# A change to a kernel

A Trainium2 kernel in raw Bass. Each change is traced through the code before it is run; then its result is given, and at the end why.

## The inputs

From the reference program:

~~~python
D_MODEL = 1024
BATCH = 1
SEQ = 256
DEPTH = 2
EPS = 1e-6
A_GROUPS = 4
A_GROUP_DIM = 128
A_CHUNK = 128
A_WIDTH = A_GROUPS * A_GROUP_DIM
B_WINDOWS = (2, 4, 8, 16)
B_GROUPS = 4
B_GROUP_DIM = 128
B_WIDTH = B_GROUPS * B_GROUP_DIM
C_HEADS = 8
C_HEAD = 64
C_WIDTH = C_HEADS * C_HEAD
C_DECAY_LORA = 64
C_AAA_LORA = 64
C_GATE_LORA = 128
C_LORA = C_DECAY_LORA + C_AAA_LORA + C_GATE_LORA
C_PROJ = 3 * C_WIDTH + C_LORA
C_GN_EPS = 64e-5
D_HEADS = 8
D_HEAD = 64
D_WIDTH = D_HEADS * D_HEAD
D_GROUPS = 2
D_STATE = 128
D_CONV = 4
D_CHUNK = 128
D_CONV_DIM = D_WIDTH + 2 * D_GROUPS * D_STATE
N_BRANCH = 4
BRANCH_WIDTH = 512
IN_SPLITS = (2 * A_WIDTH, B_WIDTH, C_PROJ, D_WIDTH, D_CONV_DIM, D_HEADS, N_BRANCH * D_MODEL)
IN_DIM = sum(IN_SPLITS)
D_FF = 3584
N_EXPERTS = 8
TOP_K = 2
N_DENSE = (DEPTH + 1) // 2
N_MOE = DEPTH // 2
kernel_name = 'hybrid_gated_4mixer_moe_trunk'
F32 = jnp.float32
~~~

The reference program's inputs, by name, type and shape:

~~~text
x: float32 [1, 256, 1024]
norm_mix_g: float32 [2, 1024]
w_in: float32 [2, 1024, 8968]
a_ln_g: float32 [2, 512]
a_ln_b: float32 [2, 512]
a_w_s: float32 [2, 4, 128, 128]
a_b_s: float32 [2, 4, 128]
b_w_pool: float32 [2, 4, 128, 128]
b_scale: float32 [2, 512]
c_mix: float32 [2, 1792]
c_w0: float32 [2, 512]
c_w2: float32 [2, 64, 512]
c_a0: float32 [2, 512]
c_a2: float32 [2, 64, 512]
c_g2: float32 [2, 128, 512]
c_k_k: float32 [2, 512]
c_k_a: float32 [2, 512]
c_r_k: float32 [2, 8, 64]
c_ln_g: float32 [2, 512]
c_ln_b: float32 [2, 512]
d_conv_w: float32 [2, 4, 1024]
d_conv_b: float32 [2, 1024]
d_dt_bias: float32 [2, 8]
d_a_log: float32 [2, 8]
d_skip: float32 [2, 8]
d_norm_g: float32 [2, 512]
w_branch: float32 [2, 4, 512, 1024]
w_out: float32 [2, 1024, 1024]
norm_ffn_g: float32 [2, 1024]
ffn_w_gate: float32 [1, 1024, 3584]
ffn_w_up: float32 [1, 1024, 3584]
ffn_w_down: float32 [1, 3584, 1024]
moe_router: float32 [1, 1024, 8]
moe_w_gate: float32 [1, 8, 1024, 3584]
moe_w_up: float32 [1, 8, 1024, 3584]
moe_w_down: float32 [1, 8, 3584, 1024]
norm_final_g: float32 [1024]
~~~

## The kernel

This version passes the check below. Parts that the changes do not touch are left out, as marked.

~~~python
from contextlib import ExitStack
import concourse.bass as bass
from concourse import mybir
F32 = mybir.dt.float32
F32R = mybir.dt.float32r
ALU = mybir.AluOpType
ACT = mybir.ActivationFunctionType
AX_X = mybir.AxisListType.X
P = 128
T = 256
D = 1024
DT = D // P
L = 2
NCH = T // P
FF = 3584
FT = FF // P
E = 8
# ... lines 18 to 21 left out
CAP = 96
BLK = 16
CW = BLK * P
RING = 6
# ... lines 26 to 32 left out
NS = 11
N_SLOTS = 5
# ... lines 35 to 37 left out
N_MERGE = 3 * STEPS
# ... lines 39 to 47 left out
N_LATE = N_MERGE + N_OUT
N_MIX = NZ + N_LATE
N_GU = FT
N_DOWN = DT * FT // BLK
GROUPS = FF // 512
N_FFN = N_GU + N_DOWN
FFN0 = N_MIX
MIX1 = N_MIX + N_FFN
MOE0 = MIX1 + N_MIX
# ... lines 57 to 113 left out
    for stage, bank in uses:
# ... lines 115 to 118 left out
M_PLAN, M_TOTAL = bank_plan(M_USES)
# ... lines 120 to 124 left out
G_PLAN, G_TOTAL = bank_plan(G_USES)
def trunk(nc, x_in, stream, pp_in, cc_in, sw_in, rep_in, out):
    with ExitStack() as ctx:
        def sb(name, shape):
            return ctx.enter_context(nc.sbuf_tensor(name, shape, F32))
        def sem(name):
            return ctx.enter_context(nc.semaphore(name))
# ... lines 132 to 145 left out
        small = sb("small", [P, 256])
        arena_at = -(-nc.sbuf_base // 32) * 32
        arena = sb("arena", [P, 31336])
        def part(name, at, shape):
            return nc.alloc_sbuf_tensor_at(name, [P] + shape, F32R, offset=arena_at + 4 * at)
        ring_low = nc.alloc_sbuf_tensor_at("ring_low", [P, RING, CW], F32R, offset=ring_at)
        gbank = [ctx.enter_context(nc.psum_tensor(f"g{i}", [P, 512], F32)) for i in range(4)]
        mbank = [ctx.enter_context(nc.psum_tensor(f"m{i}", [P, 512], F32)) for i in range(4)]
        def area(at, n):
            return arena[:, at:at + n]
        def tiles(at, n, w=T):
            return area(at, n * w).rearrange("p (n t) -> p n t", n=n)
        def const(name, n=P):
            return cc[:, CC[name]:CC[name] + n]
        def par(l, name, j=0, rows=P):
# ... lines 161 to 165 left out
        ident, ones, heads = const("ident"), const("ones"), const("heads")
# ... lines 167 to 222 left out
        mg_high = part("mg_high", 15976, [DT, T])
# ... lines 224 to 227 left out
        gu = tiles(4096, FT)
        sil = tiles(11264, 7)
        sil2 = area(11264, 1024).rearrange("p (i f) -> p i f", i=2)
        gu_high = part("gu_high", 4096, [FT, T])
        gu_low = part("gu_low", 15976, [FT, T])
        w_high = part("w_high", 23144, [2, CW])
        gu_tmp = area(13056, T)
        crow = tiles(20072, E)
        xg = tiles(18024, DT)
        moe_tmp = area(16000, 512)
# ... lines 238 to 257 stand in the diff
        landed = [sem(f"landed{i}") for i in range(RING)]
        chunks_used = sem("chunks_used")
        g_drained = [sem(f"g_drained{i}") for i in range(4)]
        m_filled = [sem(f"m_filled{i}") for i in range(4)]
# ... lines 262 to 274 left out
        high_ready = sem("high_ready")
        low_ready = sem("low_ready")
# ... lines 277 to 283 left out
        S = {n: sem(n) for n in (
            "conv_done conv_silu dt_raw dt_exp cs_ready seg_ready seg_exp "
            "mt_ready d_endraw d_endexp xde_ready er_ready csc_ready yd_ready ydsq "
            "v_stats v_std vn_ready wm_ready ya_ready pooled zc_mixed lora_ready "
# ... lines 288 to 294 stand in the diff
            eng.wait_ge(m_filled[bank], l * M_TOTAL[bank] + n)
        def m_free(eng, l, stage):
            bank, n = M_PLAN[stage]
            if l * M_TOTAL[bank] + n > 1:
                eng.wait_ge(m_drained[bank], l * M_TOTAL[bank] + n - 1)
        def m_done(eng, l, stage):
            bank, n = M_PLAN[stage]
            eng.wait_ge(m_drained[bank], l * M_TOTAL[bank] + n)
        def g_free(eng, l, unit):
            bank, n = G_PLAN[unit]
            if l * G_TOTAL[bank] + n > 1:
                eng.wait_ge(g_drained[bank], l * G_TOTAL[bank] + n - 1)
        def g_done(eng, l, unit):
            bank, n = G_PLAN[unit]
            eng.wait_ge(g_drained[bank], l * G_TOTAL[bank] + n)
# ... lines 310 to 334 left out
        def half_free(eng, l, m, b):
            at = 2 * (l * N_LATE + m) + b - N_SLOTS
# ... lines 337 to 352 left out
        block = ctx.enter_context(nc.Block())
        @block.sync
        def _(sp):
            first = CC["ident"]
# ... lines 357 to 385 left out
        def _(pe):
            pe.wait_ge(consts_in, 16)
            def mm(o, a, b, start=True, stop=True):
                return pe.matmul(o, a, b, start=start, stop=stop, skip_group_check=True)
            def three(o, high, low, x_high, x_low, start, stop):
                mm(o, high, x_high, start, False)
                mm(o, high, x_low, False, False)
                return mm(o, low, x_high, False, stop)
# ... lines 394 to 416 left out
            def turn(l, stage, parts):
# ... lines 418 to 421 left out
            def project(l, lo, hi):
                for n in range(lo, hi):
                    name, i = Z_UNITS[n]
                    slot = (chunk0(l) + n) % RING
                    split = 1 <= n <= NS
                    if split:
                        pe.wait_ge(low_ready, l * (NS + N_FFN) + n)
                        low = ring_low[:, slot, :].rearrange("p (b m) -> p b m", b=BLK)
                        high = w_high[:, n % 2, :].rearrange("p (b m) -> p b m", b=BLK)
                    else:
                        w = chunk(chunk0(l) + n)
                    if name == "v":
# ... lines 434 to 436 left out
                        wl = ring_low[:, slot, :].rearrange("p (k f) -> p k f", k=4)
                        wh = w_high[:, n % 2, :].rearrange("p (k f) -> p k f", k=4)
# ... lines 439 to 677 left out
            def merge_quarters(l, lo, hi):
                for n in range(lo, hi):
                    (step, unit), part = MERGE_CHUNKS[n // 4], n % 4
                    half, quarter = part // 2, part % 2
                    wh, wl = halves(l, n // 4, half)
# ... lines 683 to 699 left out
            def merge(l):
                merge_quarters(l, SIDE_END, 12 * STEPS)
                for i, b in ((0, 0), (1, 0), (0, 1), (1, 1), (2, 0), (2, 1), (3, 0), (3, 1)):
                    wh, wl = halves(l, N_MERGE + i, b)
                    if b == 0:
                        g_free(pe, l, ("out", i))
                    for j in range(2):
                        for k in range(4):
                            kt = 4 * b + k
# ... lines 709 to 737 left out
            def tokens(i):
                for c in range(NCH):
                    bank, n = G_PLAN[("out", 2 * i + c)]
# ... lines 741 to 752 left out
            def ffn_split():
                low = [ring_low[:, i, :].rearrange("p (b m) -> p b m", b=BLK) for i in range(RING)]
                high = [w_high[:, i, :].rearrange("p (b m) -> p b m", b=BLK) for i in range(2)]
# ... lines 756 to 792 left out
            def expert_chunk(e, n):
                slot = (N_CHUNKS + n) % RING
                pe.wait_ge(landed[slot], e * (16 * N_FFN // RING) + 16 * ((N_CHUNKS + n) // RING + 1))
                return ring[:, slot, :]
            def overflowed(e):
                done = e * (2 * GROUPS + 4) + (FT + 4)
                for n in range(N_GU):
# ... lines 800 to 803 left out
                    for k in range(4):
                        for j in range(4):
                            last = mm(gbank[2 * up + j // 2][:, (j % 2) * T:(j % 2 + 1) * T], w[:, k, j, :], h[:, 4 * half_k + k, :],
                                      half_k == 0 and k == 0 and j % 2 == 0, half_k == 1 and k == 3)
                    last.then_inc(chunks_used, 1)
                pe.wait_ge(ffn_drained, done + 2 * GROUPS)
                for k in range(FT):
                    if k % 2 == 0:
                        w = expert_chunk(e, N_GU + k // 2).rearrange("p (b m) -> p b m", b=BLK)
                    for d in range(DT):
                        last = mm(mbank[d // 2][:, (d % 2) * T:(d % 2 + 1) * T], w[:, (k % 2) * DT + d, :], gu[:, k, :],
# ... lines 815 to 837 stand in the diff
                        k = 2 * i + j
                        o = bank[i % 2][:, j * T:(j + 1) * T]
                        mm(o, ytok_high[:, k * P:(k + 1) * P], back, True, False)
# ... lines 841 to 904 stand in the diff
                pe.wait_ge(S["chosen_ready"], 1)
                mm(mbank[1][:, 16:24], const("incl_up"), chosen[:, 0, :], True, True)
                mm(mbank[1][:, 24:32], ones[:, 0:P], chosen[:, 0, :], False, False)
                mm(mbank[1][:, 24:32], const("incl_up"), chosen[:, 1, :], False, True)
# ... lines 909 to 917 stand in the diff
                    pe.transpose(mbank[0][0:E, c * P:(c + 1) * P], place_tok[:, c, 0:E], ident)
                    last = pe.transpose(mbank[1][0:E, c * P:(c + 1) * P], comb_tok[:, c, 0:E], ident)
                last.then_inc(S["rows_turned"], 1)
# ... lines 921 to 923 left out
                for e in range(E):
                    last = mm(gbank[e // 2][:, (e % 2) * T:(e % 2 + 1) * T], ident[0:E, e:e + 1].to_broadcast([E, P]), routeT[:, 0, :])
# ... lines 926 to 928 left out
            for l in range(L):
# ... lines 930 to 965 left out
        def _(act):
# ... lines 967 to 981 left out
            def evacuate(l, units):
                for unit in units:
                    name, i = unit
                    act.wait_ge(chunks_used, unit_chunk(l, unit) + 1)
                    src = gb(unit)[:, :]
# ... lines 987 to 1149 left out
            def z_high(l, n):
                c = chunk0(l) + n
                act.wait_ge(landed[c % RING], 16 * (c // RING + 1))
                if l and n <= 2:
                    act.wait_ge(chunks_used, chunk0(l))
                A(w_high[:, n % 2, :], ring[:, c % RING, :], ACT.Copy).then_inc(high_ready, 1)
            def split_h(n):
                for i in range(4):
                    act.wait_ge(h_ready, DT * n + 2 * i + 2)
                    A(h_high[:, 2 * i:2 * i + 2, :], h[:, 2 * i:2 * i + 2, :], ACT.Copy).then_inc(S["h_split_high"], 1)
            def high(n):
                slot = (FFN0 + n) % RING
                act.wait_ge(landed[slot], 16 * ((FFN0 + n) // RING + 1))
                A(w_high[:, n % 2, :], ring[:, slot, :], ACT.Copy).then_inc(high_ready, 1)
            def dense():
                for s in range(FT):
                    act.wait_ge(chunks_used, FFN0 + s + 1)
                    if s >= 7:
                        act.wait_ge(ffn_drained, s - 6)
                    A(sil[:, s % 7, :], gbank[s % 4][:, 0:T], ACT.Silu).then_inc(silu_done, 1)
                    high(s + 2)
# ... lines 1171 to 1179 stand in the diff
                    A(ytok_high[:, i * 512:(i + 1) * 512], mbank[2 + i][0:CAP, :], ACT.Copy).then_inc(S["y_ready"], 1)
            def moe_high(n):
                slot = (MOE0 + n) % RING
# ... lines 1183 to 1224 stand in the diff
            def overflowed(e):
                for g in range(GROUPS):
                    act.wait_ge(chunks_used, e * N_FFN + (N_CHUNKS + 4 * g + 2))
                    for i in range(2):
                        A(sil2[:, i, :], gbank[i][:, :], ACT.Silu).then_inc(silu_done, 1)
            for l in range(L):
                norm(lambda i: act.wait_ge(ffn_drained, FT + i + 1) if l else act.wait_ge(x_loaded[i], 16), lambda: filled(act, l, "norm1"),
# ... lines 1232 to 1235 left out
                for n in range(10):
                    act.wait_ge(chunks_used, chunk0(l) + n + 1)
# ... lines 1238 to 1332 left out
        def _(dve):
# ... lines 1334 to 1471 left out
            def mixer_c(l):
# ... lines 1473 to 1478 left out
                q.step(V.tensor_copy(spread.rearrange("p (h m) -> p h m", h=H), along(ident[0:H, 0:H], 64)), S["spread_ready"])
# ... lines 1480 to 1552 left out
                for c in range(NCH):
# ... lines 1554 to 1569 left out
                    for lv in range(LEVELS):
                        z_lows(l, SIDE_AT[f"z{lv}{c}"][1] // 2 + 3)
                        off = cc[:, CC["off"] + lv * P:CC["off"] + (lv + 1) * P]
                        for g in range(2):
                            four = slice(4 * g, 4 * g + 4)
                            filled(dve, l, f"t{g}{lv}{c}")
                            src = mb(f"t{g}{lv}{c}")[:, :].rearrange("p (i t) -> p i t", i=4)
# ... lines 1577 to 1645 left out
            def products(l, lo, hi):
                for n in range(2 * STEPS):
                    step, i = n // 2, n % 2
                    if lo < 4 * MERGE_CHUNKS.index((step, 2)) + 4 <= hi:
# ... lines 1650 to 1662 left out
                        else:
                            dve.wait_ge(merged, 2 * STEPS * l + n)
                            q.add(TT(mg[n % 4], sg_of(step, i).rearrange("p (j t) -> p j t", j=2), mg[n % 4], ALU.add), merged)
                            if i == 1:
                                for p in (n % 4 - 1, n % 4):
                                    dve.wait_ge(S["mg_high_ready"], 4 * l + p + 1)
                                    TT(mg_low[p][:, :, :], mg[p], mg_high[:, 2 * p:2 * p + 2, :], ALU.subtract).then_inc(S["mg_low_ready"], 1)
            def merge(l):
                products(l, SIDE_END, 12 * STEPS)
                z_lows(l, 2 * N_LATE)
                for i in range(N_OUT):
                    unit = ("out", i)
                    dve.wait_ge(chunks_used, unit_chunk(l, unit) + 1)
                    x2 = x[:, 2 * i:2 * i + 2, :]
                    q.add(TT(x2, gb(unit)[:, :].rearrange("p (j t) -> p j t", j=2), x2, ALU.add), g_drained[G_PLAN[unit][0]])
                    if l == 1:
                        g_done(dve, l, unit)
                        for k in (2 * i, 2 * i + 1):
# ... lines 1681 to 1689 stand in the diff
                dve.wait_ge(high_ready, l * (NS + N_FFN) + n)
                slot = (chunk0(l) + n) % RING
                TT(ring_low[:, slot, :], ring[:, slot, :], w_high[:, n % 2, :], ALU.subtract).then_inc(low_ready, 1)
            def split_h(n, i):
                dve.wait_ge(S["h_split_high"], 4 * n + i + 1)
                two = slice(2 * i, 2 * i + 2)
                TT(h_low[i // 2][:, 2 * (i % 2):2 * (i % 2) + 2, :], h[:, two, :], h_high[:, two, :], ALU.subtract).then_inc(S["h_split"], 1)
            def low(n):
                dve.wait_ge(high_ready, NS + n + 1)
                slot = (FFN0 + n) % RING
                TT(ring_low[:, slot, :], ring[:, slot, :], w_high[:, n % 2, :], ALU.subtract).then_inc(low_ready, 1)
            def dense():
                for n in range(FT):
                    low(n + 1)
# ... lines 1704 to 1706 left out
                    TT(gu_tmp, gbank[n % 4][:, T:2 * T], sil[:, n % 7, :], ALU.mult).then_inc(S["gu_part"], 1)
                    dve.wait_ge(S["gu_part"], n * 2 + 1)
                    V.tensor_copy(gu_high[:, n, :], gu_tmp).then_inc(S["gu_part"], 1)
# ... lines 1710 to 1713 left out
                for i in range(4):
                    if i < 3:
                        dve.wait_ge(ffn_pair, i + 1)
                    else:
                        dve.wait_ge(chunks_used, FFN0 + N_FFN)
                    x2 = x[:, 2 * i:2 * i + 2, :]
                    TT(x2, mbank[i][:, :].rearrange("p (j t) -> p j t", j=2), x2, ALU.add).then_inc(ffn_drained, 1)
                dve.wait_ge(ffn_drained, FT + 4)
            def overflowed(e):
                done = e * (2 * GROUPS + 4) + (FT + 4)
                for g in range(GROUPS):
                    dve.wait_ge(chunks_used, e * N_FFN + (N_CHUNKS + 4 * g + 4))
                    for i in range(2):
                        dve.wait_ge(silu_done, e * (2 * GROUPS) + (FT + 2 * g + i + 1))
                        TT(gu[:, 4 * g + 2 * i:4 * g + 2 * i + 2, :], gbank[2 + i][:, :].rearrange("p (j t) -> p j t", j=2),
                           sil2[:, i, :].rearrange("p (j t) -> p j t", j=2), ALU.mult).then_inc(ffn_drained, 1)
                dve.wait_ge(chunks_used, e * N_FFN + (N_CHUNKS + N_FFN))
                m2 = moe_tmp.rearrange("p (j t) -> p j t", j=2)
                for i in range(4):
                    x2 = x[:, 2 * i:2 * i + 2, :]
                    dve.wait_ge(S["b_done"], e * 4 + (i + 1))
# ... lines 1735 to 1806 stand in the diff
                    V.memset(mbank[i][0:CAP, :], 0.0).then_inc(S["zeroed"], 1)
                q.add(V.memset(small[:, 82:118], 0.0), v_seq)
                q.step(V.memset(restart, 1.0))
                q.step(V.memset(restart[:, 0:16:8], 0.0))
                merge(1)
                m_done(dve, 1, "norm2")
                q.step(V.reciprocal(tok_scale, tok_rms), S["scale_ready"])
                dve.wait_ge(m_filled[1], L * M_TOTAL[1] + 1)
                flat2 = lambda i: rt[:, 16 * i:16 * i + 16]
                r3 = lambda i: flat2(i).rearrange("p (c e) -> p c e", c=NCH)
                v1, v2, dd = small[:, 32:34], small[:, 34:36], small[:, 36:38]
                p1, p2_ = small[:, 40:42], small[:, 42:44]
                logits = mbank[1][:, 0:16].rearrange("p (c e) -> p c e", c=NCH)
                def pick(lg, top, first):
                    q.step(V.tensor_reduce(top, lg, AX_X, ALU.max))
                    q.step(TT(r3(4), lg, along(top, E), ALU.is_equal))
                    q.step(V.tensor_tensor_scan(flat2(5), restart, flat2(4), 0.0, ALU.mult, ALU.add))
                    q.step(V.scalar_tensor_tensor(flat2(first), flat2(5), 1.0, flat2(4), ALU.is_equal, ALU.mult))
# ... lines 1825 to 1828 left out
                q.step(TT(dd, v1, v2, ALU.subtract))
                q.step(TT(dd, dd, tok_scale, ALU.mult), S["logits_top"])
                for c in range(NCH):
# ... lines 1832 to 1838 stand in the diff
                for c in range(NCH):
                    htok_lows(1, c)
                dve.wait_ge(S["probs"], 1)
                q.add(TT(r3(4), r3(1), along(p1, E), ALU.mult), v_seq)
                q.step(TT(r3(5), r3(2), along(p2_, E), ALU.mult))
                q.step(TT(comb_tok[:, :, 0:E], r3(4), r3(5), ALU.add), S["comb_ready"])
                V.memset(back.bitcast(F32), 0.0).then_inc(S["back_ready"], 1)
            def htok_lows(i, c):
                dve.wait_ge(S["htok_high_ready"], 2 * i + c + 1)
                two = slice(i * 512, (i + 1) * 512)
                V.scalar_tensor_tensor(htok_low[:, c, two], gbank[2 * i + c][:, :], tok_scale[:, c:c + 1], htok_high[:, c, two],
                                       ALU.mult, ALU.subtract).then_inc(S["htok_low_ready"], 1)
            def again():
                own = Count(dve, S["rows_ready"])
                for c in range(NCH):
                    own.step(V.tensor_scalar(rstd[:, c * P:(c + 1) * P], ident, tok_scale[:, c:c + 1], None, ALU.mult))
# ... lines 1855 to 1903 left out
def kernel(x, norm_mix_g, w_in, a_ln_g, a_ln_b, a_w_s, a_b_s, b_w_pool, b_scale, c_mix, c_w0, c_w2, c_a0, c_a2, c_g2,
# ... lines 1905 to 1940 left out
    for l in range(L):
        put = {"norm_mix": cols(f(norm_mix_g)[l]), "norm_ffn": cols(f(norm_ffn_g)[l]), "mix": cols(f(c_mix)[l]), "w0": cols(f(c_w0)[l]),
# ... lines 1943 to 1952 left out
    for l in range(L):
        put = {"w_s": f(a_w_s)[l].transpose(2, 0, 1).reshape(P, 512), "pool": f(b_w_pool)[l].transpose(1, 0, 2).reshape(P, 512),
# ... lines 1955 to 1966 left out
    put = {"ident": i == j, "ones": np.ones((P, T)), "heads": i // 64 == j // 64, "strict_up": i < j, "incl_up": i <= j,
# ... lines 1968 to 1972 left out
           "slots": np.tile(np.arange(CAP), (P, 1)), "slot": np.arange(P)[:, None]}
# ... lines 1974 to 1988 left out
~~~

## The check

Each version is built for the chip and then run in the instruction-level simulator with its race detector on. The run must end, and the outputs must be finite and agree with the reference within bounds. A version can fail by a data race, a semaphore race, a deadlock, NaN or inf, wrong values, a read of memory that it has not written, or a refusal by the build. The simulator fills memory that was never written with NaN and refuses most reads of bytes that still belong to an earlier tile.

## Change 1, to the kernel above

~~~diff
--- before.py
+++ after.py
@@ -238,20 +238,20 @@
         routeT = area(16512, 1024)[0:E].rearrange("p (i t) -> p i t", i=4)
         rt = area(17536, 256)
         htok_high = part("htok_high", 22120, [NCH, D])
-        htok_low = part("htok_low", 27776, [NCH, D])
-        hg_high = part("hg_high", 24168, [DT, CAP])
-        hg_low = part("hg_low", 27000, [DT, CAP])
-        we_high = [part(f"we_high{i}", at, [CW]) for i, at in enumerate((0, CW, 24936))]
+        htok_low = part("htok_low", 27752, [NCH, D])
+        hg_high = part("hg_high", 26216, [DT, 2 * CAP])
+        hg_low = part("hg_low", 29800, [DT, 2 * CAP])
+        we_high = [part(f"we_high{i}", at, [CW]) for i, at in enumerate((0, CW, 24168))]
         eu_high = part("eu_high", 4096, [FT, CAP])
         eu_low = part("eu_low", 6784, [FT, CAP])
         sil_tok = area(9472, 1024)[0:CAP].rearrange("p (b f) -> p b f", b=2)
         hid_tok = area(10496, 1024)[0:CAP].rearrange("p (b f) -> p b f", b=2)
-        put_r = part("put_r", 13952, [NCH, CAP])
+        put_r = part("put_r", 13312, [NCH, 2 * CAP])
         put = put_r[:, :, :].bitcast(F32)
         back = part("back", 14144, [T])[0:CAP, :]
         ytok_high = part("ytok_high", 14400, [D])[0:CAP, :]
         ytok_low = part("ytok_low", 11520, [D])[0:CAP, :]
-        tok_scale, tok_rms, slot_scale = small[:, 44:46], small[:, 46:48], small[0:CAP, 48:49]
+        tok_scale, tok_rms, slot_scale = small[:, 44:46], small[:, 46:48], small[0:CAP, 48:50]
         restart = small[:, 64:80]
         comb_tok = small[:, 82:100].rearrange("p (c e) -> p c e", c=NCH)
         place_tok = small[:, 100:118].rearrange("p (c e) -> p c e", c=NCH)
@@ -288,7 +288,7 @@
             "cum_ready e_ready kr_ready krsq ss_ready ss_sqrt rk_ready ab_ready x_ready "
             "s0_ready cent osq yc_ready gated b_done logits_top probs comb_ready xg_ready scale_ready chosen_ready htok_high_ready htok_low_ready slot_ready back_turned y_low_out rows_in rows_ready rows_turned crow_filled h_again "
             "out_ready counted htok_done flag_ready put_ready back_ready "
-            "by_head_ready spread_ready sr_ready vr_ready reset_ready y_high_ready y_low_ready mg_high_ready mg_low_ready hg_filled hg_high_ready hg_ready silu_tok hid_ready hid_turned eu_high_ready eu_ready y_ready zeroed back_filled back_drained h_split h_split_high gu_part").split()}
+            "by_head_ready spread_ready sr_ready vr_ready reset_ready y_high_ready y_low_ready mg_high_ready mg_low_ready hg_filled weights_filled hg_high_ready hg_ready silu_tok hid_ready hid_turned eu_high_ready eu_ready y_ready zeroed back_filled back_drained h_split h_split_high gu_part").split()}
         flag = ctx.enter_context(nc.sbuf_tensor("flag", [P, 2], mybir.dt.int32))
         def filled(eng, l, stage):
             bank, n = M_PLAN[stage]
@@ -815,23 +815,30 @@
                                   k == 0 and d % 2 == 0, k == FT - 1)
                     if k % 2:
                         last.then_inc(chunks_used, 1)
-            def gather(e):
-                for src in (htok_high, htok_low):
-                    if src is htok_low:
-                        pe.wait_ge(S["htok_low_ready"], 4)
-                    for i in range(2):
-                        for j in range(4):
-                            for c in range(NCH):
-                                k = 4 * i + j
-                                last = mm(mbank[i][:, j * CAP:(j + 1) * CAP], src[:, c, k * P:(k + 1) * P], put_r[:, c, :],
-                                          src is htok_high and j == 0 and c == 0, src is htok_low and c == 1)
-                        if src is htok_low:
-                            if i:
-                                pe.wait_ge(S["comb_ready"], 1)
-                                for c in range(NCH):
-                                    last = mm(mbank[1][0:CAP, 4 * CAP:4 * CAP + 1], put[:, c, :],
-                                              comb_tok[:, c, e:e + 1] if isinstance(e, int) else comb_tok[:, c, bass.ds(e, 1)], c == 0, c == 1)
-                            last.then_inc(S["hg_filled"], 1)
+            def gather(pair, first=False):
+                def block(src, i, j):
+                    k = 2 * i + j
+                    for c in range(NCH):
+                        last = mm(gbank[i][:, j * 2 * CAP:(j + 1) * 2 * CAP], src[:, c, k * P:(k + 1) * P], put_r[:, c, :],
+                                  src is htok_high and j == 0 and c == 0, src is htok_low and c == 1)
+                    return last
+                if first:
+                    for i in range(4):
+                        for j in range(2):
+                            block(htok_high, i, j)
+                    pe.wait_ge(S["htok_low_ready"], 4)
+                for i in range(4):
+                    for src in ((htok_low,) if first else (htok_high, htok_low)):
+                        for j in range(2):
+                            last = block(src, i, j)
+                    last.then_inc(S["hg_filled"], 1)
+                pe.wait_ge(S["comb_ready"], 1)
+                for par in range(2):
+                    for c in range(NCH):
+                        weight = comb_tok[:, c, par:par + 1] if first else comb_tok[:, c, bass.ds(pair * 2 + (2 + par), 1)]
+                        last = mm(mbank[1][0:CAP, 4 * CAP + par:4 * CAP + par + 1], put[:, c, par * CAP:(par + 1) * CAP], weight,
+                                  par == 0 and c == 0, c == 1)
+                last.then_inc(S["weights_filled"], 1)
             def give_back(lo, bank=mbank):
                 for i in (lo, lo + 1):
                     for j in range(2):
@@ -841,64 +848,79 @@
                         last = mm(o, ytok_low[:, k * P:(k + 1) * P], back, False, True)
                     last.then_inc(S["back_filled"], 1)
             def experts():
-                low = [ring_low[:, i, :].rearrange("p (k f) -> p k f", k=4) for i in range(RING)]
-                high = [we_high[i][:, :].rearrange("p (k f) -> p k f", k=4) for i in range(3)]
-                with pe.Fori(0, E) as e:
-                    groups = e * GROUPS
-                    for n in range(N_FFN):
-                        if n == 0:
-                            pe.wait_ge(S["hg_ready"], e * 2 + 2)
-                        if n < N_GU and n % 4 == 0:
-                            pe.wait_ge(S["hid_ready"], groups + max(n // 4 - 1, 0))
-                        if n >= N_GU and n % 2 == 0:
-                            pe.wait_ge(S["eu_ready"], groups + ((n - N_GU) // 2 + 1))
-                        pe.wait_ge(low_ready, e * N_FFN + (L * NS + N_FFN + n + 1))
-                        wl, wh = low[(MOE0 + n) % RING], high[n % 3]
-                        for k in range(4):
-                            if n < N_GU:
-                                bank = gbank[2 * (n // 4 % 2) + n % 4 // 2]
-                                kt = 4 * (n % 2) + k
-                                last = three(bank[0:CAP, :], hg_high[:, kt, :], hg_low[:, kt, :], wh[:, k, :], wl[:, k, :],
-                                             kt == 0, kt == DT - 1)
-                            else:
-                                kt = 2 * (n - N_GU) + k // 2
-                                last = three(mbank[2 + k % 2][0:CAP, :], eu_high[:, kt, :], eu_low[:, kt, :], wh[:, k, :], wl[:, k, :],
-                                             kt == 0, kt == FT - 1)
-                        last.then_inc(chunks_used, 1)
-                        if n == 2:
-                            pe.wait_ge(S["y_low_out"], e * 2 + 2)
-                            pe.wait_ge(S["back_ready"], e * 2 + 1)
-                            pe.wait_ge(S["slot_ready"], e + 1)
-                            give_back(0)
-                        if n == 4:
-                            pe.wait_ge(S["back_drained"], e * 4 + 2)
-                            give_back(2)
-                        if n >= 6 and (n - 6) % 4 == 0 and n <= 30:
-                            g = (n - 6) // 4
-                            pe.wait_ge(S["hid_ready"], groups + (g + 1))
-                            if g == 0:
-                                pe.wait_ge(S["back_drained"], e * 4 + 4)
-                                for c in range(NCH):
-                                    last = pe.transpose(mbank[c][0:CAP, 4 * CAP:4 * CAP + P], put[:, c, :], ident)
-                                last.then_inc(S["back_turned"], 1)
-                            elif g == 1:
-                                pe.wait_ge(S["back_ready"], e * 2 + 3)
-                            else:
-                                pe.wait_ge(S["eu_ready"], groups + (g - 1))
-                            for j in range(4):
-                                last = pe.transpose(mbank[g % 2][:, j * CAP:(j + 1) * CAP], hid_tok[:, g % 2, j * P:(j + 1) * P],
-                                                    ident[0:CAP, 0:CAP])
-                            last.then_inc(S["hid_turned"], 1)
-                        if n == 36:
-                            pe.wait_ge(S["put_ready"], e * NCH + 2 * NCH)
-                            pe.wait_ge(S["eu_ready"], groups + GROUPS)
-                            gather(e + 1)
-                pe.wait_ge(S["slot_ready"], E + 1)
-                pe.wait_ge(S["hg_ready"], 2 * E + 2)
+                with pe.Fori(0, E // 2 - 1) as pair:
+                    for par in range(2):
+                        expert(lambda n, c: pair * (2 * n) + (par * n + c), lambda n, c: pair * n + c, par)
+                        if par:
+                            gather(pair)
+                        expert_end(lambda n, c: pair * (2 * n) + (par * n + c), par)
+                for par in range(2):
+                    expert(lambda n, c: (E - 2 + par) * n + c, lambda n, c: (E // 2 - 1) * n + c, par)
+                    expert_end(lambda n, c: (E - 2 + par) * n + c, par)
                 pe.wait_ge(S["y_low_out"], 2 * E + 2)
                 pe.wait_ge(S["back_ready"], 2 * E + 1)
                 give_back(0)
                 give_back(2, gbank)
+            def expert_pass(at, n, par):
+                wl = ring_low[:, (MOE0 + n) % RING, :].rearrange("p (k f) -> p k f", k=4)
+                wh = we_high[n % 3][:, :].rearrange("p (k f) -> p k f", k=4)
+                pe.wait_ge(low_ready, at(N_FFN, L * NS + N_FFN + n + 1))
+                for k in range(4):
+                    if n < N_GU:
+                        bank = gbank[2 * (n // 4 % 2) + n % 4 // 2]
+                        kt, mine = 4 * (n % 2) + k, slice(par * CAP, (par + 1) * CAP)
+                        last = three(bank[0:CAP, :], hg_high[:, kt, mine], hg_low[:, kt, mine], wh[:, k, :], wl[:, k, :],
+                                     kt == 0, kt == DT - 1)
+                    else:
+                        kt = 2 * (n - N_GU) + k // 2
+                        last = three(mbank[2 + k % 2][0:CAP, :], eu_high[:, kt, :], eu_low[:, kt, :], wh[:, k, :], wl[:, k, :],
+                                     kt == 0, kt == FT - 1)
+                last.then_inc(chunks_used, 1)
+            LAST_PART = 37
+            def expert(at, pair_at, par):
+                for n in range(LAST_PART):
+                    if n < 2 and par == 0:
+                        pe.wait_ge(S["hg_ready"], pair_at(4, 2 * n + 2))
+                    if n == 2 and par == 0:
+                        pe.wait_ge(S["hg_ready"], pair_at(4, 4))
+                    if n < N_GU and n % 4 == 0:
+                        pe.wait_ge(S["hid_ready"], at(GROUPS, max(n // 4 - 1, 0)))
+                    if n >= N_GU and n % 2 == 0:
+                        pe.wait_ge(S["eu_ready"], at(GROUPS, (n - N_GU) // 2 + 1))
+                    expert_pass(at, n, par)
+                    if n == 2:
+                        pe.wait_ge(S["y_low_out"], at(2, 2))
+                        pe.wait_ge(S["back_ready"], at(2, 1))
+                        if par == 0:
+                            pe.wait_ge(S["slot_ready"], pair_at(1, 1))
+                        give_back(0)
+                    if n == 4:
+                        pe.wait_ge(S["back_drained"], at(4, 2))
+                        give_back(2)
+                    if n >= 6 and (n - 6) % 4 == 0 and n <= 30:
+                        g = (n - 6) // 4
+                        pe.wait_ge(S["hid_ready"], at(GROUPS, g + 1))
+                        if g == 0:
+                            pe.wait_ge(S["back_drained"], at(4, 4))
+                            for c in range(NCH):
+                                last = pe.transpose(mbank[c][0:CAP, 4 * CAP:4 * CAP + P], put[:, c, par * CAP:(par + 1) * CAP], ident)
+                            last.then_inc(S["back_turned"], 1)
+                        elif g == 1:
+                            pe.wait_ge(S["back_ready"], at(2, 3))
+                        else:
+                            pe.wait_ge(S["eu_ready"], at(GROUPS, g - 1))
+                        for j in range(4):
+                            last = pe.transpose(mbank[g % 2][:, j * CAP:(j + 1) * CAP], hid_tok[:, g % 2, j * P:(j + 1) * P],
+                                                ident[0:CAP, 0:CAP])
+                        last.then_inc(S["hid_turned"], 1)
+                if par:
+                    pe.wait_ge(S["put_ready"], pair_at(2 * NCH, 4 * NCH))
+                    pe.wait_ge(S["eu_ready"], at(GROUPS, GROUPS))
+            def expert_end(at, par):
+                for n in range(LAST_PART, N_FFN):
+                    if n >= N_GU and n % 2 == 0:
+                        pe.wait_ge(S["eu_ready"], at(GROUPS, (n - N_GU) // 2 + 1))
+                    expert_pass(at, n, par)
             def router():
                 routed(3)
                 tokens(1)
@@ -909,9 +931,9 @@
                 mm(mbank[1][:, 32:40], ones[:, 0:P], chosen[:, 0, :], False, False)
                 mm(mbank[1][:, 32:40], ones[:, 0:P], chosen[:, 1, :], False, True).then_inc(S["counted"], 1)
                 pe.wait_ge(S["flag_ready"], 1)
-                pe.wait_ge(S["put_ready"], NCH)
+                pe.wait_ge(S["put_ready"], 2 * NCH)
                 pe.wait_ge(S["htok_high_ready"], 4)
-                gather(0)
+                gather(0, True)
             def again():
                 pe.wait_ge(S["back_drained"], 4 * E + 4)
                 for c in range(NCH):
@@ -1171,9 +1193,10 @@
                 for n in range(FT + 2, N_FFN):
                     act.wait_ge(chunks_used, FFN0 + n - 1)
                     high(n)
-            def gathered():
-                for i in range(2):
-                    A(hg_high[:, 4 * i:4 * i + 4, :], mbank[i][:, 0:4 * CAP].rearrange("p (j s) -> p j s", j=4), ACT.Copy)\
+            def gathered(pair_at):
+                for i in range(4):
+                    act.wait_ge(S["hg_filled"], pair_at(4, i + 1))
+                    A(hg_high[:, 2 * i:2 * i + 2, :], gbank[i][:, 0:4 * CAP].rearrange("p (j s) -> p j s", j=2), ACT.Copy)\
                         .then_inc(S["hg_high_ready"], 1)
             def output():
                 for i in range(2):
@@ -1183,42 +1206,47 @@
                 act.wait_ge(landed[slot], 16 * ((MOE0 + n) // RING + 1))
                 act.wait_ge(chunks_used, MOE0 - N_OUT)
                 A(we_high[n][:, :], ring[:, slot, :], ACT.Copy).then_inc(high_ready, 1)
-            def expert_part(e, n, turn=0):
+            def expert_part(at, n):
                 slot = (MOE0 + n) % RING
-                act.wait_ge(landed[slot], e * (16 * N_FFN // RING) + turn * (16 * N_FFN // RING) + 16 * ((MOE0 + n) // RING + 1))
-                act.wait_ge(chunks_used, e * N_FFN + turn * N_FFN + (MOE0 + n - 2))
+                act.wait_ge(landed[slot], at(16 * N_FFN // RING, 16 * ((MOE0 + n) // RING + 1)))
+                act.wait_ge(chunks_used, at(N_FFN, MOE0 + n - 2))
                 A(we_high[n % 3][:, :], ring[:, slot, :], ACT.Copy).then_inc(high_ready, 1)
                 if n == 2:
-                    act.wait_ge(chunks_used, e * N_FFN + MOE0)
-                    act.wait_ge(S["back_filled"], e * 4)
+                    act.wait_ge(chunks_used, at(N_FFN, MOE0))
+                    act.wait_ge(S["back_filled"], at(4, 0))
                     act.wait_ge(S["zeroed"], 2)
                     output()
                 if n % 4 == 0 and 4 <= n <= N_GU:
                     g = n // 4 - 1
-                    act.wait_ge(chunks_used, e * N_FFN + (MOE0 + n - 2))
+                    act.wait_ge(chunks_used, at(N_FFN, MOE0 + n - 2))
                     A(sil_tok[:, g % 2, :], gbank[2 * (g % 2)][0:CAP, :], ACT.Silu).then_inc(S["silu_tok"], 1)
                 if n == 9:
-                    act.wait_ge(S["hid_turned"], e * GROUPS + 1)
+                    act.wait_ge(S["hid_turned"], at(GROUPS, 1))
                     for c in range(NCH):
                         A(back[:, c * P:(c + 1) * P], mbank[c][0:CAP, 4 * CAP:4 * CAP + P], ACT.Copy).then_inc(S["back_ready"], 1)
                 if n >= 9 and (n - 9) % 4 == 0 and n <= 33:
                     g = (n - 9) // 4
-                    act.wait_ge(S["hid_turned"], e * GROUPS + (g + 1))
+                    act.wait_ge(S["hid_turned"], at(GROUPS, g + 1))
                     A(eu_high[:, 4 * g:4 * g + 4, :], mbank[g % 2][:, 0:4 * CAP].rearrange("p (j s) -> p j s", j=4), ACT.Copy)\
                         .then_inc(S["eu_high_ready"], 1)
-                if n == 39:
-                    act.wait_ge(S["hg_filled"], e * 2 + 4)
-                    gathered()
             def experts():
-                act.wait_ge(S["hg_filled"], 2)
-                gathered()
-                with act.Fori(0, E - 1) as e:
+                gathered(lambda n, c: c)
+                with act.Fori(0, E // 2 - 1) as pair:
+                    for par in range(2):
+                        at = lambda n, c: pair * (2 * n) + (par * n + c)
+                        after = lambda n, c: pair * (2 * n) + (par * n + n + c)
+                        for n in range(2, N_FFN):
+                            expert_part(at, n)
+                            if par and n == 39:
+                                gathered(lambda n, c: pair * n + (n + c))
+                        for n in range(2):
+                            expert_part(after, n)
+                for e in (E - 2, E - 1):
                     for n in range(2, N_FFN):
-                        expert_part(e, n)
-                    for n in range(2):
-                        expert_part(e, n, 1)
-                for n in range(2, N_FFN):
-                    expert_part(E - 1, n)
+                        expert_part(lambda n, c: e * n + c, n)
+                    if e < E - 1:
+                        for n in range(2):
+                            expert_part(lambda n, c: (e + 1) * n + c, n)
                 act.wait_ge(chunks_used, N_CHUNKS)
                 act.wait_ge(S["back_filled"], 4 * E)
                 output()
@@ -1681,9 +1709,9 @@
                             ins = V.tensor_scalar(xg[:, k, :], x[:, k, :], par(l, "norm_ffn", k), None, ALU.mult)
                             (q.add(ins, S["xg_ready"]) if k % 2 else q.add(ins, v_seq))
                         if i in (1, 2):
-                            expert_low(0, i - 1)
-            def expert_low(e, n, turn=0):
-                dve.wait_ge(high_ready, e * N_FFN + turn * N_FFN + (L * NS + N_FFN + n + 1))
+                            expert_low(lambda n, c: c, i - 1)
+            def expert_low(at, n):
+                dve.wait_ge(high_ready, at(N_FFN, L * NS + N_FFN + n + 1))
                 slot = (MOE0 + n) % RING
                 TT(ring_low[:, slot, :], ring[:, slot, :], we_high[n % 3][:, :], ALU.subtract).then_inc(low_ready, 1)
             def z_low(l, n):
@@ -1735,72 +1763,77 @@
                     TT(m2, mbank[i][:, :].rearrange("p (j t) -> p j t", j=2), over(crow[:, e, :], 2), ALU.mult).then_inc(ffn_drained, 1)
                     dve.wait_ge(ffn_drained, done + (2 * GROUPS + i + 1))
                     TT(x2, m2, x2, ALU.add).then_inc(S["b_done"], 1)
-            def put_tokens(e):
-                for c in range(NCH):
-                    ins = V.tensor_scalar(put_r[:, c, :], const("slots", CAP), 1.0, place_tok[:, c, e:e + 1] if isinstance(e, int)
-                                          else place_tok[:, c, bass.ds(e, 1)], ALU.add, ALU.is_equal)
-                    ins.then_inc(S["put_ready"], 1)
-            def gathered():
-                for i in range(2):
-                    TT(hg_low[:, 4 * i:4 * i + 4, :], mbank[i][:, 0:4 * CAP].rearrange("p (j s) -> p j s", j=4),
-                       hg_high[:, 4 * i:4 * i + 4, :], ALU.subtract).then_inc(S["hg_ready"], 1)
-            def give_back(e, lo, bank=mbank):
+            def put_tokens(pair, first=False):
+                for par in range(2):
+                    for c in range(NCH):
+                        place = place_tok[:, c, par:par + 1] if first else place_tok[:, c, bass.ds(pair * 2 + (2 + par), 1)]
+                        ins = V.tensor_scalar(put_r[:, c, par * CAP:(par + 1) * CAP], const("slots", CAP), 1.0, place, ALU.add, ALU.is_equal)
+                        ins.then_inc(S["put_ready"], 1)
+            def gathered(pair_at):
+                for i in range(4):
+                    dve.wait_ge(S["hg_high_ready"], pair_at(4, i + 1))
+                    TT(hg_low[:, 2 * i:2 * i + 2, :], gbank[i][:, 0:4 * CAP].rearrange("p (j s) -> p j s", j=2),
+                       hg_high[:, 2 * i:2 * i + 2, :], ALU.subtract).then_inc(S["hg_ready"], 1)
+                dve.wait_ge(S["weights_filled"], pair_at(1, 1))
+                V.tensor_copy(slot_scale, mbank[1][0:CAP, 4 * CAP:4 * CAP + 2]).then_inc(S["slot_ready"], 1)
+            def give_back(at, lo, bank=mbank):
                 for i in (lo, lo + 1):
-                    dve.wait_ge(S["back_filled"], e * 4 + (i + 1))
+                    dve.wait_ge(S["back_filled"], at(4, i + 1))
                     x2 = x[:, 2 * i:2 * i + 2, :]
                     TT(x2, bank[i % 2][:, :].rearrange("p (j t) -> p j t", j=2), x2, ALU.add).then_inc(S["back_drained"], 1)
-            def weighed(e):
-                V.tensor_copy(slot_scale, mbank[1][0:CAP, 4 * CAP:4 * CAP + 1]).then_inc(S["slot_ready"], 1)
-            def expert_part(e, n, turn=0):
-                expert_low(e, n, turn)
+            def expert_part(at, pair_at, n, par):
+                expert_low(at, n)
                 if n == 2:
                     for i in range(2):
-                        dve.wait_ge(S["y_ready"], e * 2 + (i + 1))
+                        dve.wait_ge(S["y_ready"], at(2, i + 1))
                         TT(ytok_low[:, i * 512:(i + 1) * 512], mbank[2 + i][0:CAP, :], ytok_high[:, i * 512:(i + 1) * 512],
                            ALU.subtract).then_inc(S["y_low_out"], 1)
                 if n == 4:
-                    give_back(e, 0)
+                    give_back(at, 0)
                 if n == 6:
-                    give_back(e, 2)
+                    give_back(at, 2)
                 if n >= 6 and (n - 6) % 4 == 0 and n <= 30:
                     g = (n - 6) // 4
-                    dve.wait_ge(chunks_used, e * N_FFN + (MOE0 + 4 * g + 4))
-                    dve.wait_ge(S["silu_tok"], e * GROUPS + (g + 1))
-                    dve.wait_ge(S["hid_turned"], e * GROUPS + max(g - 1, 0))
-                    if g == 0:
-                        dve.wait_ge(S["slot_ready"], e + 1)
-                    V.scalar_tensor_tensor(hid_tok[:, g % 2, :], gbank[2 * (g % 2) + 1][0:CAP, :], slot_scale, sil_tok[:, g % 2, :],
+                    dve.wait_ge(chunks_used, at(N_FFN, MOE0 + 4 * g + 4))
+                    dve.wait_ge(S["silu_tok"], at(GROUPS, g + 1))
+                    dve.wait_ge(S["hid_turned"], at(GROUPS, max(g - 1, 0)))
+                    if g == 0 and par == 0:
+                        dve.wait_ge(S["slot_ready"], pair_at(1, 1))
+                    V.scalar_tensor_tensor(hid_tok[:, g % 2, :], gbank[2 * (g % 2) + 1][0:CAP, :], slot_scale[:, par:par + 1], sil_tok[:, g % 2, :],
                                            ALU.mult, ALU.mult).then_inc(S["hid_ready"], 1)
                 if n >= 10 and (n - 10) % 4 == 0 and n <= 34:
                     g = (n - 10) // 4
-                    dve.wait_ge(S["eu_high_ready"], e * GROUPS + (g + 1))
+                    dve.wait_ge(S["eu_high_ready"], at(GROUPS, g + 1))
                     TT(eu_low[:, 4 * g:4 * g + 4, :], mbank[g % 2][:, 0:4 * CAP].rearrange("p (j s) -> p j s", j=4),
                        eu_high[:, 4 * g:4 * g + 4, :], ALU.subtract).then_inc(S["eu_ready"], 1)
-                if n == 10:
-                    dve.wait_ge(S["back_turned"], e + 1)
-                    put_tokens(e + 1)
-                if n == 40:
-                    dve.wait_ge(S["hid_turned"], e * GROUPS + GROUPS)
-                    dve.wait_ge(S["hg_high_ready"], e * 2 + 4)
-                    gathered()
-                    weighed(e + 1)
             def experts():
-                dve.wait_ge(S["hg_high_ready"], 2)
-                gathered()
-                weighed(0)
-                with dve.Fori(0, E - 1) as e:
+                gathered(lambda n, c: c)
+                with dve.Fori(0, E // 2 - 1) as pair:
+                    for par in range(2):
+                        at = lambda n, c: pair * (2 * n) + (par * n + c)
+                        after = lambda n, c: pair * (2 * n) + (par * n + n + c)
+                        for n in range(2, N_FFN):
+                            expert_part(at, lambda n, c: pair * n + c, n, par)
+                            if par and n == 10:
+                                dve.wait_ge(S["back_turned"], at(1, 1))
+                                put_tokens(pair)
+                            if par and n == 40:
+                                gathered(lambda n, c: pair * n + (n + c))
+                        for n in range(2):
+                            expert_low(after, n)
+                for e in (E - 2, E - 1):
                     for n in range(2, N_FFN):
-                        expert_part(e, n)
-                    for n in range(2):
-                        expert_part(e, n, 1)
-                for n in range(2, N_FFN):
-                    expert_part(E - 1, n)
+                        expert_part(lambda n, c: e * n + c, lambda n, c: (E // 2 - 1) * n + c, n, e % 2)
+                    if e < E - 1:
+                        for n in range(2):
+                            expert_low(lambda n, c: (e + 1) * n + c, n)
                 for i in range(2):
                     dve.wait_ge(S["y_ready"], 2 * E + i + 1)
                     TT(ytok_low[:, i * 512:(i + 1) * 512], mbank[2 + i][0:CAP, :], ytok_high[:, i * 512:(i + 1) * 512],
                        ALU.subtract).then_inc(S["y_low_out"], 1)
-                give_back(E, 0)
-                give_back(E, 2, gbank)
+                at = lambda n, c: E * n + c
+                give_back(at, 0)
+                give_back(at, 2, gbank)
             def router():
                 for i in (2, 3):
                     dve.wait_ge(m_drained[i], L * M_TOTAL[i])
@@ -1832,7 +1865,7 @@
                     htok_lows(0, c)
                 dve.wait_ge(S["counted"], 1)
                 q.step(TT(place_tok[:, :, 0:E], mbank[1][:, 16:32].rearrange("p (c e) -> p c e", c=NCH), r3(0), ALU.mult))
-                put_tokens(0)
+                put_tokens(0, True)
                 q.step(V.tensor_reduce(small[:, 80:81], mbank[1][:, 32:40], AX_X, ALU.max))
                 q.step(V.tensor_scalar(small[:, 80:81], small[:, 80:81], CAP + 0.5, None, ALU.is_gt))
                 q.step(V.tensor_copy(flag[:, 0:1], small[:, 80:81]), S["flag_ready"])
~~~

### Trace

1. The diff, hunk by hunk.
 - Layout: `htok_low` 27752, `hg_high`/`hg_low` doubled at 26216/29800, `we_high[2]` at 24168, `put_r` doubled at 13312, `slot_scale` two columns.
 - Semaphores: `weights_filled` is added.
 - PE `gather`: takes a pair of experts, writes `gbank[0..3]` instead of `mbank[0..1]`, and puts weights in `mbank[1]` columns 384:386.
 - PE `experts`: loop over pairs, split at n = 37. The router waits `put_ready` 4 and calls `gather(0, True)`.
 - ACT: `gathered` reads `gbank[i]` in four steps; counts go through `at`.
 - DVE: `expert_low` and `give_back` get `at`; `put_tokens`, `gathered` and the loops are by pair; the router calls `put_tokens(0, True)`.

2. Layout, in words.
 - `htok_high` is 22120 to 24168, `we_high[2]` 24168 to 26216, and `hg_high` 26216 + 8·192 = 27752.
 - `htok_low` is 27752 to 29800, and `hg_low` 29800 + 1536 = 31336, exactly the arena's end.
 - `put_r` is 13312 + 384 = 13696, between `gu_tmp` (ends 13312) and `back` (14144).
 - No two of these overlap. Other arena names at 13312 and 27752 in layer 1 are on left-out lines, so nothing is concluded there. In `small`, columns 48:50 sit between `tok_rms` (46:48) and `restart` (64:80).

3. Shapes and accumulation in `gather`.
 - Each block is 192 columns. Two blocks make 384 fp32, within one bank of 512.
 - `start` is set only for `htok_high`, j = 0, c = 0, in each bank. By the Trainium skill's PSUM page that clears the written bits of the whole bank in the touched quadrants. The j = 1 block then overwrites, and its c = 1 adds.
 - The low blocks add onto set bits. For weights, par 0 clears and par 1 finds its column's bit clear. The sums are right if the bank belongs to PE alone at that time.

4. Who owns `gbank` when the first `gather` starts?
 - DVE `htok_lows(i, c)` reads it: `V.scalar_tensor_tensor(htok_low[:, c, two], gbank[2 * i + c][:, :], ...)` with `.then_inc(S["htok_low_ready"], 1)`.
 - With i = 0 it reads banks 0 and 1; with i = 1, banks 2 and 3. The earlier `gather` wrote `mbank[0]` and `mbank[1]`, so its high half could run beside these reads. The new target is the same four banks.

5. Waits before the first `gather`.
 - PE in `router` has `pe.wait_ge(S["flag_ready"], 1)`, `pe.wait_ge(S["put_ready"], 2 * NCH)` (4) and `pe.wait_ge(S["htok_high_ready"], 4)`, then `gather(0, True)`.
 - Inside, `if first:` runs `block(htok_high, i, j)` for i = 0, 1, 2, 3, j = 0, 1. Only afterwards comes `pe.wait_ge(S["htok_low_ready"], 4)`.
 - Thus 16 matmuls write all four banks before that wait.

6. Is each bank's DVE read covered by another wait?
 - DVE order is `htok_lows(0, c)`, wait `counted`, `place_tok`, `put_tokens(0, True)` raising `put_ready` to 4, the maximum, the comparison, the flag copy raising `flag_ready`, then `for c in range(NCH): htok_lows(1, c)`.
 - For banks 0 and 1 the reads precede the `put_ready` and `flag_ready` increments on the strict FIFO DVE, with several waited steps between. Those banks are plausibly covered.
 - For banks 2 and 3 the reads come after `flag_ready`. None of the three PE waits depends on them. `htok_high_ready` reaching 4 shows only that ACT's high copies are done.
 - DVE itself waits `htok_high_ready` 3 and 4 before those reads, so reaching 4 is what also releases the DVE read of bank 3. PE and DVE are released by the same event.

7. Could the matmuls of banks 0 and 1 act as a delay?
 - Eight matmuls of 192 columns come first, but time is no ordering. PE then issues `block(htok_high, 2, 0)` with its clearing start while DVE may be reading `gbank[2][:, :]`, 512 columns.
 - Columns 0:384 of `gbank[2]` and `gbank[3]` are both read by DVE and written by PE with no semaphore edge from read to write. Even without a byte overlap, the PSUM page counts TensorE write with VectorE read in one bank and quadrant as a collision.
 - The suspicion does not close; the later `htok_low_ready` wait does not guard the high blocks, which come before it. If PE wins, `htok_low` gets values of the gathered product, so the results would also be wrong.

8. The looped gather.
 - After n = 36 with par = 1, PE has waited `eu_ready` `at(7, 7)`, which implies all `hid_tok` reads of `gbank` are over, as does the SiLU behind them.
 - In trip 0, `put_ready` `pair_at(4, 8)` is met by the 4 from the router plus 4 from `put_tokens(pair)`. The last trip, pair 2, needs 16, and 4·4 = 16 are posted. `put_tokens` waits `back_turned` `at(1, 1)`, which is 2 in trip 0, after both transposes of `put`.
 - Place columns are `pair*2 + 2 + par`: 2, 3 first and 6, 7 last, all within E = 8. This closes.

9. Draining gathered banks.
 - ACT `gathered` waits `hg_filled` 4·pair + 4 + i + 1; four increments come per gather. DVE waits `hg_high_ready` alike and raises `hg_ready`.
 - The next expert waits `hg_ready` 2 at n = 0, which covers k tiles 0..3 and banks 0 and 1, then 4 at n = 1. Bank 2 is first written at n = 4, after that.
 - ACT's n = 39 step needs `chunks_used` 37 of the expert, met by passes 0..36 before the gather. No cycle appears there.

10. Weights and slot scale.
 - DVE copies `mbank[1][0:CAP, 384:386]` after `weights_filled`. `give_back(0)` writes `mbank[1]` after PE waits `slot_ready` `pair_at(1, 1)`. The first `hid_tok` with par = 0 waits the same count before its scalar read, and par = 1 reuses it.
 - The final experts 6 and 7 use `pair_at` constant 3, so `slot_ready` 4 is needed, and 1 + 3 copies are posted. Closed.

11. Weighing. The looped pair protocol holds in the counts checked. The one open fault is in the router's first gather: PE's high blocks write `gbank[2]` and `gbank[3]` while DVE's `htok_lows(1, c)` reads them, with `htok_low_ready` waited only afterwards. The missing edge exists on every schedule, and it comes before any wrong value reaches the output. The forecast is a data race reported on these PSUM banks.

Verdict before the run: it fails with a data race (chance of passing: 4 in 100).

### Result

The version failed with a data race.

~~~text
PsumBankConflict: PSUM bank conflict (core 0): PE WRITE(g2) and the earlier DVE READ(g2) both use PSUM bank 2, partitions 0-31, and nothing orders them: the earlier instruction is DVE instruction #936 and engine PE is only synchronized with DVE instructions through #935.
Prior Instruction I-16301 : DVE TensorScalarPtr wait:S[htok_high_ready]>=3 out=[dt.float32r@htok_low_67_set+512:[[2048, 128], [1, 512]]] in=[dt.float32@g2_set:[[512, 128], [1, 512]], dt.float32@small_set+44:[[256, 128], [1, 1]], dt.float32r@htok_high_66_set+512:[[2048, 128], [1, 512]]] op0=AluOpType.mult reverse0=False op1=AluOpType.subtract reverse1=False apply_transpose=False is_tensor_scalar_addr=False is_scalar_tensor_tensor=True is_tensor_tensor_scan=False negate_second_output=False  update:S[htok_low_ready]++1
Current Instruction I-8434 :  PE Matmult out=[dt.float32@g2_set:[[512, 128], [1, 192]]] in=[dt.float32r@put_r_75_set:[[384, 128], [1, 192]], dt.float32r@htok_high_66_set+512:[[2048, 128], [1, 128]]] start_tensor_calc=True stop_tensor_calc=False tile_size=(128, 128) tile_position=(0, 0) 
~~~

## Trying a fix

Step 7 found this: `PE WRITE(g2)` is `block(htok_high, 2, 0)`, and DVE #936, waiting `htok_high_ready` 3, is `htok_lows(1, 0)`; PE is synchronized only through #935. Each bank's first write needs its own DVE read's `htok_low_ready` count, `i + 1`, which also covers `g3`.

~~~diff
--- before.py
+++ after.py
@@ -825,7 +825,7 @@
                 if first:
                     for i in range(4):
+                        pe.wait_ge(S["htok_low_ready"], i + 1)
                         for j in range(2):
                             block(htok_high, i, j)
-                    pe.wait_ge(S["htok_low_ready"], 4)
                 for i in range(4):
                     for src in ((htok_low,) if first else (htok_high, htok_low)):
~~~

DVE raises `htok_low_ready` in bank order, so count `i + 1` puts the read of `gbank[i]` before its first write, and count 4 still precedes the low blocks. DVE reaches those reads without needing `gather`, so no cycle appears. The pair counts rechecked from the code close. What remains is the moved layout: left-out arena names may likely overlap `put_r` or `htok_low`, a fault this race would have hidden. Chance of passing: 82 in 100.

The patched version deadlocked.

~~~text
DeadlockException: Deadlock detected!
simulate(): machine quiescent with 14 timeline(s) still parked — deadlock:
  The program has branches, so an instruction said to be still to come may never run.
  Core 0: PE is stuck at I-11200 (EventSemaphore, just before kernel.py:389): put_ready (Sem201) is 16 and must be >= 20. Everything found on this core that adds to it has run; DVE I-16706 (TensorScalarPtr, kernel.py:1770) is the last in program order.
  Core 0: ACT is stuck at I-14166 (Acti
~~~

### A second try, on top of the first

The first cause and its patch held: the race is gone, and a second fault that it hid now shows. PE waits for `put_ready` 20 while it is 16. `expert` waits `pair_at(2 * NCH, 4 * NCH)` whenever `par` is 1. The unrolled last pair passes `E // 2 - 1`, so it asks 3 * 4 + 8 = 20. DVE posts 4 in `put_tokens(0, True)` and 4 in each of three trips, 16 in all, and no fifth call exists, because no `gather` follows the last pair. The change set this off by placing waits that belong to `gather` inside the shared `expert`. The repair has to ask them only before a `gather(pair)`. Moving both into the loop's `if par:` keeps their counts and adds no needless tokens. The ACT line is cut off in the message.

~~~diff
--- before.py
+++ after.py
@@ -853,4 +853,6 @@
                         expert(lambda n, c: pair * (2 * n) + (par * n + c), lambda n, c: pair * n + c, par)
                         if par:
+                            pe.wait_ge(S["put_ready"], pair * (2 * NCH) + 4 * NCH)
+                            pe.wait_ge(S["eu_ready"], pair * (2 * GROUPS) + 2 * GROUPS)
                             gather(pair)
                         expert_end(lambda n, c: pair * (2 * n) + (par * n + c), par)
@@ -914,7 +916,4 @@
                                                 ident[0:CAP, 0:CAP])
                         last.then_inc(S["hid_turned"], 1)
-                if par:
-                    pe.wait_ge(S["put_ready"], pair_at(2 * NCH, 4 * NCH))
-                    pe.wait_ge(S["eu_ready"], at(GROUPS, GROUPS))
             def expert_end(at, par):
                 for n in range(LAST_PART, N_FFN):
~~~

Trips 0 to 2 now ask `put_ready` 8, 12 and 16, all posted, and the last pair asks none. `expert_end` still waits for `eu_ready` at n = 38 and n = 40, so its operands stay ordered. For the last pair `hg_ready` asks 16 and `slot_ready` 4, both posted. The earlier trips ran to this point without a reported race. The closing `give_back` calls, value bounds and left-out branches remain untested, a modest risk. Chance of passing: 88 in 100.

The patched version passed the check.

The passing run confirms both repairs together; the patched version was not run on a chip. The patch cures both faults and keeps the pairing. Counts 1 and 2 add no new order, because those reads precede `flag_ready` on DVE. For banks 2 and 3 it gives up only what was unsafe, a bank's matmuls beside that bank's own read, and the matmuls queued behind each wait start later with it; the bank 2 matmuls may still run beside the read of bank 3. "The pair counts rechecked from the code close" was false: the tail lacked four. The feared arena overlap did not show.

## Why change 1 failed

Two rules decide the case. By the Trainium skill's PSUM page, two engines must not touch one bank and quadrant at once, so a write and another engine's access there need an order between them. `htok_low_ready` is the only count that DVE raises on the reads of banks 2 and 3, and it was waited for after the high blocks. The old kernel was protected by its target: the high half went to `mbank[0]` and `mbank[1]`, which those reads do not touch. A chip would be exposed too: by that page a collision raises `PSUM_COLLISION` and colliding reads mostly return wrong data (not run).

The second rule is that a wait must not ask for more than the program posts. The old kernel asked for `put_ready` in each trip and matched it with `put_tokens(e + 1)`. The change made the wait part of a helper that the tail calls as well, while the call that posts now stands only in the loop.

The trace in hindsight. Steps 5 to 7 decided the race: the wait placed after the high blocks, the reads placed after `flag_ready`, and banks 2 and 3 left open. The message confirms bank 2; bank 3 has the same order in the code.

Step 8 counts the loop rightly, and its "This closes" holds for the loop alone. No step recounts that wait in the tail, although step 10 does so for `slot_ready`.

Step 11's "The one open fault" is false: the second run showed another, and the patched version has neither.

Step 6 called banks 0 and 1 only "plausibly covered". Synchronization up to the instruction just before the reported read settles this, since `htok_lows(0, c)` comes earlier. Step 2 left other arena names open on left-out lines; the passing run reported no fault there.

To carry over. When a matmul group is moved to other PSUM banks, list every other engine's last earlier access to the new banks, reads and writes alike, and find the wait that orders it before the first matmul write there, the clearing one included. When a loop body becomes a helper that is also called in a peeled tail, recount each wait there against the increments posted.
